# A change to a kernel

A Trainium2 kernel in Tile. Each change is traced through the code before it is run; then its result is given, and at the end why.

## The inputs

From the reference program:

~~~python
D_MODEL = 1024
BATCH = 1
SEQ = 256
DEPTH = 1
D_MIX = D_MODEL
HG_WIDTH = D_MIX // 2
HG_DK = 128
HG_DV = 128
HG_HEADS = HG_WIDTH // HG_DV
HG_CHUNK = 64
NSA_WIDTH = D_MIX - HG_WIDTH
NSA_DH = 64
NSA_HEADS = NSA_WIDTH // NSA_DH
NSA_KV_HEADS = 2
NSA_GROUP = NSA_HEADS // NSA_KV_HEADS
CMP_LEN = 32
CMP_STRIDE = 16
SLC_LEN = 64
SLC_TOPK = 16
WIN = 512
Q_BLOCK = 128
PLE_DIM = 256
PEER_HEADS = 8
PEER_NKEYS = 128
PEER_N = PEER_NKEYS * PEER_NKEYS
PEER_DKEY = 256
PEER_TOPK = 16
PEER_TOKEN_BLOCK = 128
EPS = 1e-6
KV_WIDTH = NSA_KV_HEADS * NSA_DH
SPLIT_SIZES = (HG_WIDTH, HG_WIDTH, HG_WIDTH, HG_WIDTH, NSA_WIDTH,
               KV_WIDTH, KV_WIDTH, KV_WIDTH, KV_WIDTH, KV_WIDTH, KV_WIDTH, 3 * NSA_HEADS)
SPLIT_POINTS = tuple(int(v) for v in np.cumsum(SPLIT_SIZES)[:-1])
D_IN = int(sum(SPLIT_SIZES))
DEPTH_2 = 2
GRID_W = 64
CTX_LEN = 256
N_MIXERS = 4
HEAD_DIM = 64
ROPE_THETA = 10000.0
NA_HEADS = 16
NA_WIN_H = 8
NA_WIN_W = 16
GQA_HEADS = 16
SWA_HEADS = 16
def setup_inputs(seed=0):
    out = dict(first_inputs(seed))
    for name, value in second_inputs(seed + 1).items():
        if name != "x":
            out[name + "_2"] = value
    return out
def setup_inputs(seed=0):
    import zlib
    import numpy as np
    out = dict(_drawn_inputs(seed))
    spreads = {}
    factors = {'hg_lb_logits': 5.987,
     'hg_out_norm': 4.235,
     'nsa_q_norm': 3.884,
     'nsa_k_norm': 4.191,
     'cmp_pe': 2.918,
     'nsa_out_norm': 3.095,
     'ffn_norm': 2.823,
     'ple_gate_norm': 8.0,
     'ada_b_2': 3.045,
     'norm_mix_2': 8.0,
     'norm_ffn_2': 8.0,
     'norm_final_2': 2.718,
     'na_rpb_2': 8.0,
     'gqa_q_gain_2': 8.0,
     'gqa_k_gain_2': 8.0}
    for name, (base, spread) in spreads.items():
        noise = np.random.default_rng([zlib.crc32(name.encode()), seed]).standard_normal(out[name].shape)
        drawn = base * np.exp(spread * noise) if base else spread * noise
        out[name] = __import__('jax').numpy.asarray(drawn.astype(out[name].dtype))
    for name, factor in factors.items():
        out[name] = (out[name] * factor).astype(out[name].dtype)
    return out
~~~

## The kernel

This version passes the check below. Parts that the changes do not touch are left out, as marked.

~~~python
import math
from contextlib import ExitStack, contextmanager
import numpy as np
import concourse.bass as bass
import concourse.tile as tile
from concourse import mybir
from concourse._compat import with_exitstack
import concourse._compat as _compat
def _warn_once_fixed(msg, *args, **kwargs):
    kwargs.pop("level", None)
    pass
_compat.warn_once_per_call_stack = _warn_once_fixed
# ... lines 13 to 18 left out
FT = mybir.dt.float32
FR = mybir.dt.float32r
# ... lines 21 to 24 left out
OP = mybir.AluOpType
AX = mybir.AxisListType
PSUM = bass.MemoryType.PSUM
T = 256
D = 1024
KT = 8
EPS = 1e-6
BIG = 1e30
NADA = 32
AEV = 1
EARLY = 110
# ... lines 36 to 42 stand in the diff
E1 = 3
H1 = 3
S1 = 3
S2 = 0
C1 = 1
C2 = 2
ADA_BUFS = 4
HID = 2816
FTL = HID // 128
(G_MIX, G_FFN, G_PLE, G_NM0, G_NM1, G_NF0, G_NF1) = range(7)
class K:
# ... lines 54 to 61 stand in the diff
            kw["reuse_waits"] = "tile"
        return ctx.enter_context(self.tc.tile_pool(name=name, bufs=bufs, **kw))
    def uid(self, s):
        self.n += 1
        return f"{s}_{self.n}"
    def t(self, pool, shape, dt, tag, bufs=None):
        kw = {} if bufs is None else {"bufs": bufs}
        return pool.tile(shape, dt, name=self.uid(tag), tag=tag, **kw)
# ... lines 70 to 74 left out
    def dump(self, name, ap, dst=None):
        if name in self.dbg:
            o = self.dbg[name]
            self.nc.sync.dma_start(o if dst is None else dst(o), ap)
    def wload(self, src, shape=None, sub=None):
        nc = self.nc
        n = 1024 if shape is None else int(np.prod(shape))
        raw = self.t(self.wraw, [128, 1024], FT, "wraw")
        view = raw[:, :n]
        if shape is not None:
            names = " ".join("abc"[:len(shape)])
            view = view.rearrange(f"p ({names}) -> p {names}", **dict(zip("abc", shape)))
        nc.sync.dma_start(view, src)
        hi = self.t(self.whi, [128, 1024], FR, "whi")
        lo = self.t(self.wlo, [128, 1024], FR, "wlo")
        nc.scalar.activation(hi[:, :n], raw[:, :n], AF.Copy)
        (sub or nc.vector).tensor_sub(lo[:, :n], raw[:, :n], hi[:, :n].bitcast(FT))
        return hi, lo
    def psum(self, ctx, **banks):
        self.banks = banks
        self.pp = self.pool(ctx, self.uid("psum"), 1, PSUM)
        self.turn = dict(rot=0, acc=0)
    def bank(self, tag):
        return self.t(self.pp, [128, 512], FT, tag, self.banks[tag])
    def turns(self, tag, of):
        if tag in self.banks:
            return self.bank(tag)
        self.turn[tag] += 1
        return self.bank(of[self.turn[tag] % 2])
    def rot(self):
        return self.turns("rot", ("s", "pj"))
    def acc(self):
        return self.turns("acc", ("pt", "po"))
    def mm3(self, ps, a, b, first, last):
        mm = self.nc.tensor.matmul
        mm(ps, a[0], b[0], start=first, stop=False)
        mm(ps, a[0], b[1], start=False, stop=False)
        mm(ps, a[1], b[0], start=False, stop=last)
    def stat_cols(self, w, c0, x, N, ps, m=128):
        hi, lo = self.wunit(w, c0)
        self.stat_unit(hi, lo, x, N, ps)
# ... lines 116 to 130 stand in the diff
            if u < len(units) - tail:
                for k, a, b in ks:
                    for x, ps in zip(xs, pss):
                        self.mm3(ps[:, :n], x(k), (a, b), k == 0, k == kt - 1)
            else:
                held += ks
            if self.every and u % self.every == self.every - 1:
                self.ada_step()
        for i, (x, ps) in enumerate(zip(xs, pss)):
            for k, a, b in held:
                self.mm3(ps[:, :n], x(k), (a, b), k == 0, k == kt - 1)
            if done:
# ... lines 143 to 149 stand in the diff
        n = groups * width
        if groups == 1:
            nc.scalar.activation(sq[:, :n], src, AF.Square, accum_out=ss[:, 0:1])
        else:
            nc.scalar.activation(sq[:, :n], src, AF.Square)
            nc.vector.reduce_sum(ss[:, :groups], sq[:, :n].rearrange("p (g w) -> p g w", g=groups), axis=AX.X)
        ms = self.t(self.small, [128, 32], FT, "st")
# ... lines 157 to 163 stand in the diff
        nc = self.nc
        xn = []
        for h in hs:
            y = self.t(self.tmp, [128, 1024], FT, "xn", bufs=2)
            r = self.rstd(h[:], junk=y)
# ... lines 169 to 175 stand in the diff
                    nc.tensor.transpose(ps[:, j * 256 + i * 128:j * 256 + i * 128 + 128],
                                        xn[i][:, k * 128:(k + 1) * 128], self.ident[:])
            for j in range(2):
                k = 2 * k2 + j
                p = ps[:, j * 256:(j + 1) * 256]
                hi, lo = x[0][:, k, off:off + 256], x[1][:, k, off:off + 256]
                if shift is None:
                    nc.scalar.activation(hi, p, AF.Copy, scale=gain[:, k:k + 1])
                    nc.vector.scalar_tensor_tensor(lo, p, gain[:, k:k + 1], hi.bitcast(FT),
                                                   op0=OP.mult, op1=OP.subtract)
                else:
                    if k % 8 in NORM_ACT:
                        nc.scalar.activation(p, p, AF.Identity, scale=gain[:, k:k + 1], bias=shift[:, k:k + 1])
                    else:
                        nc.vector.tensor_scalar(p, p, gain[:, k:k + 1], shift[:, k:k + 1], op0=OP.mult, op1=OP.add)
                    nc.scalar.activation(hi, p, AF.Copy)
                    nc.vector.tensor_sub(lo, p, hi.bitcast(FT))
    def bcast_row(self, pool, src, n, tag, bufs=None):
        t = self.t(pool, [128, n], FT, tag, bufs)
        self.nc.sync.dma_start(t[:], bass.AP(tensor=src.tensor, offset=src.offset, ap=[[0, 128], [1, n]]))
        return t
    def mixer(self):
        nc, d, tc = self.nc, self.d, self.tc
        with ExitStack() as ctx:
# ... lines 200 to 203 left out
            W = self.pool(ctx, "mixw", 1)
# ... lines 205 to 215 left out
            xs = [lambda k, i=i: (x[0][:, k, i * 128:(i + 1) * 128], x[1][:, k, i * 128:(i + 1) * 128])
# ... lines 217 to 238 left out
            kv2, gates = [], []
# ... lines 240 to 277 left out
            key = self.t(P, [128, 4, T], FT, "key")
# ... lines 279 to 314 left out
            for k2 in range(KT // 2):
# ... lines 316 to 320 left out
                hi = mT[0][:, 2 * k2:2 * k2 + 2].rearrange("p a b -> p (a b)")
                lo = mT[1][:, 2 * k2:2 * k2 + 2].rearrange("p a b -> p (a b)")
                nc.scalar.activation(hi, ps[:], AF.Copy)
                nc.vector.tensor_sub(lo, ps[:], hi.bitcast(FT))
            xs = [lambda k, i=i: (mT[0][:, k, i * 128:(i + 1) * 128], mT[1][:, k, i * 128:(i + 1) * 128])
# ... lines 326 to 336 left out
    def hgrn(self, P, W, cbm, forget, key, query, logf, vi, sg, mixed):
        nc = self.nc
        G = self.t(P, [128, 4, T], FT, "G")
        ones = self.t(P, [128, 1], FT, "ones")
# ... lines 341 to 362 left out
        q1, k1, q_in, k_in = ex
# ... lines 364 to 379 left out
        for c in range(3):
            pr, b = divmod(c, 2)
            rows = slice(b * 64, b * 64 + 64)
# ... lines 383 to 394 left out
        for pr in range(2):
            self.ada_step(H1)
            po = self.rot()
            for h in range(4):
                o = po[:, h * 128:h * 128 + 128]
                nc.tensor.matmul(o, aT[:, pr, h], vi[pr][:, h * 128:h * 128 + 128], start=(h == 0), stop=False,
                                 skip_group_check=True)
                for b in range(2):
# ... lines 403 to 405 left out
                    nc.tensor.matmul(po[b * 64:b * 64 + 64, h * 128:h * 128 + 128],
                                     q_in[:, h, c * 64:c * 64 + 64], S[c][:, h, :], start=False, stop=(h == 3),
                                     skip_group_check=True)
# ... lines 409 to 416 left out
    def nsa(self, P, W, kg, dm, cdm, cw1, cw2, cpe, kcg, nsn, qn, kv1, kv2, gates, mixed):
        nc = self.nc
        ident = self.ident
# ... lines 420 to 429 left out
        KTl = self.t(P, [128, 2, T], FT, "KTl")
# ... lines 431 to 437 left out
        ps = self.bank("nsa")
# ... lines 439 to 443 left out
        ps = self.bank("nsa")
# ... lines 445 to 448 left out
        st = self.t(P, [128, 2, 2, 128], FT, "cst")
        for g in range(2):
            for par in range(2):
                src = ps[g * 64:g * 64 + 64].rearrange("p (k t b) -> p k t b", k=2, b=2)[:, :, :, par]
# ... lines 453 to 456 left out
        for kind in range(2):
            ph = self.bank("nsa")
            for j in range(16):
                src = st[:, kind, :, j:j + 8 * 14 + 1:8]
# ... lines 461 to 466 left out
            pb = self.t(self.small, [128, 32], FT, "st")
# ... lines 468 to 490 left out
        pt = self.bank("nsa")
        nc.tensor.transpose(pt[:, :15], kcn[:15].rearrange("p g d -> p (g d)"), ident[:15, :15])
        nc.vector.tensor_copy(kcT[:, :15], pt[:, :15])
        for i in range(2):
            nk = (i + 1) * 128
# ... lines 496 to 549 left out
            po = self.bank("nsa")
            for h in range(8):
# ... lines 552 to 561 left out
                PT = self.t(W, [128, 4, 128], FT, "PT", bufs=2)
# ... lines 563 to 586 left out
    def peer(self):
        nc, d = self.nc, self.d
        with ExitStack() as ctx:
# ... lines 590 to 597 left out
            def u_tile():
# ... lines 599 to 602 left out
                hi, lo = self.wload(d["uT"][e], sub=nc.gpsimd if POOL_U[0] <= e < POOL_U[1] and e % 5 else None)
# ... lines 604 to 612 left out
            with ExitStack() as cx:
                Q = self.pool(cx, "topk", 1)
# ... lines 615 to 690 left out
            for t0 in range(0, T, 4):
                A = self.t(P, [128, 4, 128], FT, "A", bufs=2)
# ... lines 693 to 703 left out
                pv = ps[:].rearrange("p (t e) -> p t e", t=4)
# ... lines 705 to 716 left out
            for e in range(128):
# ... lines 718 to 725 left out
                hi, lo = self.wload(d["v"][:, e])
# ... lines 727 to 740 left out
        for layer in range(2):
# ... lines 742 to 763 left out
        for _ in range(n):
# ... lines 765 to 775 left out
        ps = self.bank("ada" if "ada" in self.banks else "po")
# ... lines 777 to 783 left out
    def mod(self, layer, stream, j):
        m = self.mcol[:, layer, stream]
        return m[:, 8 + 24 * j:16 + 24 * j], m[:, 24 * j:24 * j + 8]
    def gate_row(self, pool, layer, stream, j, tag):
        return self.bcast_row(pool, self.md2[layer, stream, 2048 + 3072 * j:3072 + 3072 * j], 1024, tag)
    def ple(self):
        nc, d = self.nc, self.d
        with ExitStack() as ctx:
# ... lines 792 to 798 left out
            xs = self.rows(self.x, 2)
            pxs = self.rows(px, 2)
            for n in range(2):
                pp = [self.bank("po") for _ in range(2)]
                self.move_cols(d["ple_proj"], n * 512, 512, pxs, pp, kt=2)
                pg = [self.bank("pt") for _ in range(2)]
                self.move_cols(d["ple_gate_w"], n * 512, 512, xs, pg, tail=TAIL * n)
                for i in range(2):
                    s = self.t(P, [128, 512], FT, "sig", bufs=2)
# ... lines 808 to 813 left out
    def rows(self, x, n, off=0):
        return [lambda k, i=i: (x[0][:, k, off + i * 128:off + i * 128 + 128],
                                x[1][:, k, off + i * 128:off + i * 128 + 128]) for i in range(n)]
    def residual(self, pool, w, kt, rows, streams, gates, banks, then):
        nc = self.nc
        hs = [h for t, _ in streams for h in t]
        for n in range(2):
            pss = [self.bank(b) for b in banks[n]]
            def done(i):
                y = self.t(pool, [128, 512], FT, "resid", bufs=2)
                nc.vector.tensor_mul(y[:], pss[i][:], gates[i // 2][:, n * 512:n * 512 + 512])
                hh = hs[i][:, n * 512:n * 512 + 512]
                nc.vector.tensor_add(hh, hh, y[:])
                if n and i % 2:
# ... lines 828 to 834 stand in the diff
        w_in, w_out = d["ffn_w_in"][layer], d["ffn_w_out"][layer]
        x = self.x
        with ExitStack() as ctx:
# ... lines 838 to 852 stand in the diff
                    hi, lo = self.wunit(w_in, units[len(pss)])
                    self.stat_unit(hi, lo, x, N, ps[:, :N])
                    pss.append(ps)
                pa, pg = pss[2 * f:2 * f + 2]
                a = self.t(P, [128, 512], FT, "act", bufs=2)
                nc.scalar.activation(a[:, :N], pa[:, :N], AF.Silu)
                nc.vector.tensor_mul(a[:, :N], a[:, :N], pg[:, :N])
                nc.scalar.activation(H[0][:, f], a[:, :N], AF.Copy)
                nc.vector.tensor_sub(H[1][:, f], a[:, :N], H[0][:, f].bitcast(FT))
            rows = [r for _, s in streams for r in self.rows(H, 2, 256 * s)]
            gates = [self.gate_row(P, layer, s, 1, f"gate{s}") for _, s in streams]
            self.residual(P, w_out, FTL, rows, streams, gates, [("pt", "po") * len(streams)] * 2, then)
    def split(self, hi, lo, ps, scale=None):
        nc = self.nc
        if scale is None:
            nc.scalar.activation(hi, ps, AF.Copy)
            nc.vector.tensor_sub(lo, ps, hi.bitcast(FT))
# ... lines 870 to 903 stand in the diff
        x = self.x
        with ExitStack() as ctx:
            P = self.pool(ctx, "na", 1)
            oT = (self.t(P, [128, KT, 512], FR, "oThi"), self.t(P, [128, KT, 512], FR, "oTlo"))
            with ExitStack() as cx:
                X = self.pool(cx, "nax", 1)
                V = (self.t(X, [128, 4, D], FR, "Vhi"), self.t(X, [128, 4, D], FR, "Vlo"))
                def values(s, n, bank):
                    pss = [self.bank(bank) for _ in range(2)]
                    self.move_cols(w, 2048 + n * 512, 512, self.rows(x, 2, 256 * s), pss)
                    c = slice(n * 512, n * 512 + 512)
                    for i in range(2):
                        self.split(V[0][:, 2 * s + i, c], V[1][:, 2 * s + i, c], pss[i][:])
                with self.priority(self.early):
                    self.norm_t(self.hc, x, 256, *self.mod(0, 1, 0), bank="s")
                values(1, 0, "pj")
                self.ple()
                values(1, 1, "s")
                self.norm_t(self.h, x, 0, *self.mod(0, 0, 0), bank="pt")
# ... lines 923 to 961 stand in the diff
        with ExitStack() as ctx:
            P = self.pool(ctx, "gqa", 1)
            oT = (self.t(P, [128, KT, T], FR, "oThi"), self.t(P, [128, KT, T], FR, "oTlo"))
# ... lines 965 to 975 stand in the diff
                nc.sync.dma_start(rope[:], d["rope"])
                gr = [self.bcast_row(A, d["gqa_gain"][j], 64, f"gain{j}") for j in range(4)]
                tab = self.t(A, [128, 2, 2, 2, 64], FT, "tab")
                for j in range(2):
# ... lines 980 to 998 stand in the diff
                for i in range(4):
                    self.split(V[0][:, i], V[1][:, i], pss[i][:, 256:])
                    r = self.rstd(pss[i][:, :256], 4, 64)
                    y = self.t(A, [128, 256], FT, f"kn{i}")
                    y3 = y[:].rearrange("p (h w) -> p h w", h=4)
                    nc.vector.tensor_tensor(y3, pss[i][:, :256].rearrange("p (h w) -> p h w", h=4),
                                            r[:, :4].unsqueeze(2).to_broadcast([128, 4, 64]), op=OP.mult)
                    if i < 2:
                        nc.vector.tensor_tensor(y3, y3, gr[2][:].unsqueeze(1).to_broadcast([128, 4, 64]), op=OP.mult)
                    else:
                        a, b = rotate(y3, None, 4, 1, i - 2)
                        nc.vector.tensor_add(y[:], a[:, :256], b[:, :256])
                    kn.append(y)
                for m in range(2):
                    ps = self.bank("pt")
# ... lines 1014 to 1055 stand in the diff
        with ExitStack() as ctx:
            P = self.pool(ctx, "fin", 1)
            nf = self.bcast_row(P, d["norm_final"], 1024, "nf")
            for i in range(2):
                o = self.t(P, [128, D], FT, "o", bufs=2)
                r = self.rstd(self.h[i][:], junk=o)
                nc.vector.scalar_tensor_tensor(o[:], self.h[i][:], r[:, 0:1], nf[:], op0=OP.mult, op1=OP.mult)
                nc.sync.dma_start(self.out[0, i * 128:(i + 1) * 128], o[:])
    def setup(self):
# ... lines 1065 to 1069 left out
        self.small = self.pool(ctx, "small", 8)
        self.h = []
        for i in range(2):
            h = self.t(self.consts, [128, D], FT, f"h{i}")
            nc.sync.dma_start(h[:], d["x"][i * 128:(i + 1) * 128])
            self.h.append(h)
        self.ident = self.t(self.consts, [128, 128], FT, "ident")
        nc.sync.dma_start(self.ident[:], d["ident"])
        dram = self.pool(ctx, "dram", 1, bass.MemoryType.DRAM)
        self.md = self.t(dram, [2, 2, 6 * D], FT, "md")
# ... lines 1080 to 1104 left out
def layouts(inp):
    a = {k: np.asarray(v) for k, v in inp.items()}
    f = np.float32
    C = np.ascontiguousarray
# ... lines 1109 to 1118 left out
    kn = a["nsa_k_norm"][0]
# ... lines 1120 to 1136 left out
    o["dm"], o["cdm"] = dm, cdm.reshape(128, 2, 2, 128)
    o["cw1"] = C(a["cmp_w1"][0].reshape(2, 16, 128, 64).transpose(2, 0, 1, 3))
    o["cw2"] = C(a["cmp_w2"][0].transpose(1, 0, 2))
    o["wq"] = a["peer_wq"][0]
    o["keysT"] = C(a["peer_keys"][0].reshape(16, 128, 128).transpose(2, 0, 1))
    o["uT"] = C(a["peer_u"][0].reshape(128, 128, 8, 128).transpose(1, 3, 2, 0)).reshape(128, 128, 1024)
    o["v"] = a["peer_v"][0].reshape(128, 128, 1024)
    o["iota"] = np.broadcast_to(np.arange(128, dtype=f), (128, 128)).copy()
    o["pT"] = C(a["p"][0, 0].T.reshape(2, 128, T).transpose(1, 0, 2))
    o["ple_proj"], o["ple_gate_w"] = a["ple_proj"][0], a["ple_gate_w"][0]
    o["ctx"] = a["ctx_2"][0]
    o["cc"] = C(np.stack([a["c_2"][0], a["c_ctx_2"]], 1).reshape(8, 128, 2).transpose(1, 0, 2))
    o["ada_w"] = a["ada_w_2"]
    o["ada_b"] = a["ada_b_2"].reshape(2, 48, 128)
    o["ffn_w_in"], o["ffn_w_out"] = a["ffn_w_in_2"], a["ffn_w_out_2"]
    o["na_w_qkv"], o["na_w_o"] = a["na_w_qkv_2"][0], a["na_w_o_2"][0]
    o["gqa_w_qkv"], o["gqa_w_o"] = a["gqa_w_qkv_2"][0], a["gqa_w_o_2"][0]
    o["norm_final"] = a["norm_final_2"]
    qr, qc = np.arange(256)[:, None] // 64, np.arange(256)[:, None] % 64
    kr, kc = np.arange(256)[None] // 64, np.arange(256)[None] % 64
    start = np.clip(qc - 8, 0, 48)
# ... lines 1158 to 1164 stand in the diff
    rope = np.zeros((T, 2, 2, 2, 16), f)
    for x, pos in enumerate((tt // 64, tt % 64)):
        ang = pos.astype(f)[:, None] * inv
        for y in range(2):
            rope[:, 0, x, y] = np.cos(ang)
            rope[:, 1, x, y] = np.sin(ang) * (-1 if y == 0 else 1)
    o["rope"] = C(rope.reshape(2, 128, 2, 64).transpose(1, 0, 2, 3))
    sw = lambda v: C(v.reshape(2, 2, 16)[:, ::-1]).reshape(64)
    gq, gk = a["gqa_q_gain_2"][0], a["gqa_k_gain_2"][0]
    o["gqa_gain"] = np.stack([gq, sw(gq), gk, sw(gk)])
    o["cpe"] = C(a["cmp_pe"][0].reshape(2, 16, 128).transpose(2, 0, 1))
    return o
@with_exitstack
def build(ctx, tc, d, out, dbg=None, stage=99):
    K(ctx, tc, d, out, dbg or {}).run(stage)
# ... lines 1180 to 1193 left out
~~~

## The check

Each version is built for the chip and then run in the instruction-level simulator with its race detector on. The run must end, and the outputs must be finite and agree with the reference within bounds. A version can fail by a data race, a semaphore race, a deadlock, NaN or inf, wrong values, a read of memory that it has not written, or a refusal by the build. The simulator fills memory that was never written with NaN and refuses most reads of bytes that still belong to an earlier tile. Tile gives a tile its slot at its first write; tiles of one tag take their slots in the order in which the code first writes them, while other ready work may be reordered; a deadlock over slots is found when the kernel is built. The race detector takes semaphore waits and drains, with what follows from them, as order. Queue order serves between TensorE's matmuls and transposes, except in the row-tile case below; on another engine it does not order a compute instruction's write after an earlier compute instruction's read, whatever the distance. It also counts as data races, when nothing orders them, two engines on one PSUM bank and 32-partition quadrant, reads included; two matmuls from different row tiles of one tiling mode into one bank and quadrant; and two Pool instructions in which different Q7 cores both read or both write the same 16 partitions, the cores being counted from each operand's start partition. A wait on an engine's compute instruction covers its earlier compute instructions. Most reads of SBUF or PSUM bytes last written under another tensor's name are refused, padding included.

## Change 1, to the kernel above

~~~diff
--- before.py
+++ after.py
@@ -36,7 +36,26 @@
 POOL_U = (32, 64)
 NORM_ACT = (1, 4, 6)
 TAIL = 3
-SUBS = "vvv"
+DGE = "p"
+OLO = "p"
+DGB = 2
+LAG_N = (3, 2)
+LAG_G = (3, 3)
+PB_N = 4
+PROJ = 6
+TWICE = "a"
+WIDE = 6
+SC_N = "va"
+SC_G = "va"
+PB_G = 4
+AHEAD = 2
+SUB_Q = ("v", "v")
+SUB_KV = ("vp", "pv")
+TURN = (3, 5)
+ROPE = "vpv"
+ROPE_Q = ("vpv", "vpv")
+ROPE_Z = "vv"
+SUBS = "pvv"
 SQRT = "sqrt_and_others"
 NA_O = ("pj pj s s".split(), "pt pt po po".split())
 GQA_O = ("pj pj".split(), "s s".split())
@@ -54,8 +73,11 @@
     def __init__(self, ctx, tc, d, out, dbg):
         self.ctx, self.tc, self.nc, self.d, self.out, self.dbg = ctx, tc, tc.nc, d, out, dbg
         self.n = 0
+        self.subs = [self.nc.gpsimd if c == "p" else self.nc.vector for c in SUBS]
         self.every = 0
         self.ada_keep = 48 - NADA
+    def eng(self, c):
+        return self.nc.gpsimd if c == "p" else self.nc.vector
     def pool(self, ctx, name, bufs, space=None):
         kw = {} if space is None else {"space": space}
         if space is None:
@@ -116,15 +138,19 @@
     def wunit(self, w, c0, sub=None):
         return self.wload(w[:, c0:c0 + 128].rearrange("(k p) n -> p k n", p=128), (KT, 128), sub)
     def stat_unit(self, hi, lo, x, N, ps):
+        self.stat_units([(hi, lo)], x, 0, N, [ps])
+    def stat_units(self, ws, x, c0, N, pss):
         for k in range(KT):
             s = slice(k * 128, k * 128 + 128)
-            self.mm3(ps, (hi[:, s], lo[:, s]), (x[0][:, k, :N], x[1][:, k, :N]), k == 0, k == KT - 1)
-    def move_cols(self, w, c0, n, xs, pss, kt=KT, tail=0, preload=None, done=None):
+            for (hi, lo), ps in zip(ws, pss):
+                self.mm3(ps, (hi[:, s], lo[:, s]), (x[0][:, k, c0:c0 + N], x[1][:, k, c0:c0 + N]), k == 0, k == KT - 1)
+    def move_cols(self, w, c0, n, xs, pss, kt=KT, tail=0, preload=None, done=None, subs="v"):
         step = 2 if n > 256 else 4
         units = [(k0, min(step, kt - k0)) for k0 in range(0, kt, step)]
         held = []
         for u, (k0, kk) in enumerate(units):
-            hi, lo = self.wload(w[k0 * 128:(k0 + kk) * 128, c0:c0 + n].rearrange("(k p) n -> p k n", p=128), (kk, n))
+            hi, lo = self.wload(w[k0 * 128:(k0 + kk) * 128, c0:c0 + n].rearrange("(k p) n -> p k n", p=128), (kk, n),
+                                self.eng(subs[u % len(subs)]))
             if u == 0 and preload:
                 self.preload(preload)
             ks = [(k0 + j, hi[:, j * n:j * n + n], lo[:, j * n:j * n + n]) for j in range(kk)]
@@ -143,7 +169,7 @@
                 done(i)
     def preload(self, name):
         self.tc.keep_in_program_order(self.nc.scalar.preload_act_table_set(name))
-    def rstd(self, src, groups=1, width=D, junk=None):
+    def rstd(self, src, groups=1, width=D, junk=None, keep=None):
         nc = self.nc
         sq = self.t(self.tmp, [128, 1024], FT, "sq") if junk is None else junk
         ss = self.t(self.small, [128, 32], FT, "st")
@@ -157,7 +183,7 @@
         nc.vector.tensor_scalar(ms[:, :groups], ss[:, :groups], 1.0 / width, EPS, op0=OP.mult, op1=OP.add)
         sd = self.t(self.small, [128, 32], FT, "st")
         nc.scalar.activation(sd[:, :groups], ms[:, :groups], AF.Sqrt)
-        r = self.t(self.small, [128, 32], FT, "st")
+        r = self.t(self.small, [128, 32], FT, "st") if keep is None else keep
         nc.vector.reciprocal(r[:, :groups], sd[:, :groups])
         return r
     def norm_t(self, hs, x, off, gain, shift=None, bank=None):
@@ -169,7 +195,7 @@
             nc.vector.tensor_scalar(y[:], h[:], r[:, 0:1], None, op0=OP.mult)
             xn.append(y)
         for k2 in range(KT // 2):
-            ps = self.bank(bank) if bank else self.rot()
+            ps = self.acc() if bank == "acc" else self.bank(bank) if bank else self.rot()
             for j in range(2):
                 k = 2 * k2 + j
                 for i in range(2):
@@ -828,7 +854,14 @@
                     then(*streams[i // 2])
             self.move_cols(w, n * 512, 512, rows, pss, kt=kt, tail=TAIL * n, preload=SQRT if n else None, done=done)
     def norm_mod(self, layer, j):
-        return lambda hs, s: self.norm_t(hs, self.x, 256 * s, *self.mod(layer, s, j))
+        return lambda hs, s: self.norm_t(hs, self.x, 256 * s, *self.mod(layer, s, j), bank=None if s else "acc")
+    def ffn_start(self, layer):
+        w_in = self.d["ffn_w_in"][layer]
+        self.ws = [self.wunit(w_in, c, sub) for c, sub in zip((0, HID, 128), self.subs)]
+        self.wps = [self.rot() for _ in self.ws]
+    def ffn_first(self, s):
+        c = slice(256 * s, 256 * s + 256)
+        self.stat_units(self.ws, self.x, 256 * s, 256, [ps[:, c] for ps in self.wps])
     def ffn(self, layer, streams, then):
         nc, d = self.nc, self.d
         N = 256 * len(streams)
@@ -838,15 +871,8 @@
             P = self.pool(ctx, f"ffnh{layer}", 1)
             H = (self.t(P, [128, FTL, N], FR, "Hhi"), self.t(P, [128, FTL, N], FR, "Hlo"))
             units = [c for f in range(FTL) for c in (f * 128, HID + f * 128)]
-            pss = []
-            subs = [nc.gpsimd if c == "p" else nc.vector for c in SUBS]
-            first = 3 if len(streams) > 1 else 0
-            ws = [self.wunit(w_in, c, sub) for c, sub in zip(units[:first], subs)]
-            pss = [self.rot() for _ in range(first)]
-            for _, s in streams if first else ():
-                c = slice(256 * s, 256 * s + 256)
-                for (hi, lo), ps in zip(ws, pss):
-                    self.stat_unit(hi, lo, (x[0][:, :, c], x[1][:, :, c]), 256, ps[:, c])
+            self.ffn_first(0)
+            pss = self.wps
             for f in range(FTL):
                 while len(pss) < 2 * f + 2:
                     ps = self.rot()
@@ -870,34 +896,84 @@
         else:
             nc.scalar.activation(hi, ps, AF.Copy, scale=scale)
             nc.vector.scalar_tensor_tensor(lo, ps, scale, hi.bitcast(FT), op0=OP.mult, op1=OP.subtract)
-    def heads(self, pool, q, k, v, out, nk, bias=None):
+    def stack(self, x, ps, scale=None):
+        nc = self.nc
+        for b in range(2):
+            r, o = slice(64 * b, 64 * b + 64), slice(64 - 64 * b, 128 - 64 * b)
+            if scale is None:
+                nc.scalar.activation(x[b][r], ps[r], AF.Copy)
+                nc.vector.tensor_sub(x[b][o], ps[r], x[b][r].bitcast(FT))
+            else:
+                nc.scalar.activation(x[b][r], ps[r], AF.Copy, scale=scale)
+                nc.vector.scalar_tensor_tensor(x[b][o], ps[r], scale, x[b][r].bitcast(FT),
+                                               op0=OP.mult, op1=OP.subtract)
+    def twice(self, x, lo, ps):
+        nc = self.nc
+        for b in range(2):
+            r, o = slice(64 * b, 64 * b + 64), slice(64 - 64 * b, 128 - 64 * b)
+            nc.scalar.activation(x[b][r], ps[r], AF.Copy)
+            if TWICE == "p":
+                nc.gpsimd.tensor_copy(x[b][o], x[b][r])
+            elif TWICE == "a":
+                nc.scalar.activation(x[b][o], ps[r], AF.Copy)
+            else:
+                nc.sync.dma_start(x[b][o], x[b][r])
+            nc.vector.tensor_sub(lo[r], ps[r], x[b][r].bitcast(FT))
+    def heads(self, pool, group, q, k, v, out, nk, first, last, bias=None, wide=False, scale=SC_N, pb=PB_N, ones=None, lag=LAG_N):
         nc = self.nc
         nkt = nk // 128
-        PT = (self.t(pool, [128, 4, T], FR, "PTh", bufs=2), self.t(pool, [128, 4, T], FR, "PTl", bufs=2))
-        for i in range(2):
+        PT, p_, dg = [], {}, []
+        def scores(i):
             s = slice(i * 128, i * 128 + 128)
-            ps = self.bank("s")
-            self.mm3(ps[:, :nk], (q[0][:, s], q[1][:, s]), k, True, True)
+            ps = self.rot() if wide else self.bank("s")
+            (q0, q1), (k0, k1) = q(), k()
+            nc.tensor.matmul(ps[:, :nk], q0[:, s], k0, start=True, stop=False)
+            nc.tensor.matmul(ps[:, :nk], q1[:, s], k1, start=False, stop=True)
             if bias is not None:
-                nc.vector.tensor_add(ps[:, :256], ps[:, :256], bias[:, i])
+                nc.vector.tensor_add(ps[:, :256], ps[:, :256], bias()[:, i])
             st = self.t(self.small, [128, 32], FT, "st")
             nc.vector.tensor_reduce(st[:, 0:1], ps[:, :nk], AX.X, OP.max, negate=True)
-            p = self.t(pool, [128, 512], FT, "P", bufs=4)
+            p = p_[i] = self.t(pool, [128, 512], FT, "P", bufs=pb)
             nc.scalar.activation(p[:, :nk], ps[:, :nk], AF.Exp, bias=st[:, 0:1], accum_out=st[:, 1:2])
             nc.vector.reciprocal(st[:, 2:3], st[:, 1:2])
-            if i:
+            if ones is not None:
+                if not i:
+                    dg.append(self.t(pool, [128, 2, 128], FT, "dg", bufs=DGB))
+                self.eng(DGE).tensor_scalar(dg[0][:, i], self.ident[:], st[:, 2:3], None, op0=OP.mult)
+            elif scale[i] == "a":
                 nc.scalar.activation(p[:, :nk], p[:, :nk], AF.Copy, scale=st[:, 2:3])
             else:
                 nc.vector.tensor_scalar(p[:, :nk], p[:, :nk], st[:, 2:3], None, op0=OP.mult)
+        def turn(i):
+            s = slice(i * 128, i * 128 + 128)
+            p = p_[i]
+            if not PT:
+                PT.extend(self.t(pool, [128, 4, T], FR, tag, bufs=2) for tag in ("PTh", "PTl"))
             pt = self.bank("pt")
             for kt in range(nkt):
                 nc.tensor.transpose(pt[:, kt * 128:kt * 128 + 128], p[:, kt * 128:kt * 128 + 128], self.ident[:])
             v3 = pt[:, :nk].rearrange("p (k q) -> p k q", k=nkt)
             self.split(PT[0][:, :nkt, s], PT[1][:, :nkt, s], v3)
-        po = self.bank("po")
-        for kt in range(nkt):
-            self.mm3(po[:64, :T], v(kt), (PT[0][:, kt], PT[1][:, kt]), kt == 0, kt == nkt - 1)
-        self.split(out[0], out[1], po[:64, :T])
+        def values():
+            if first:
+                group.append(self.bank("po"))
+            for kt in range(nkt):
+                self.mm3(out(group[-1]), v(kt), (PT[0][:, kt], PT[1][:, kt]), first and kt == 0,
+                         bool(last) and kt == nkt - 1)
+            if ones is not None:
+                for i in range(2):
+                    c = 256 + 128 * i
+                    nc.tensor.matmul(group[-1][:64, c:c + 128], ones[:], dg[0][:, i],
+                                     start=True, stop=True, skip_group_check=True)
+            if last:
+                last(group.pop())
+        return [(0, lambda: scores(0)), (lag[0], lambda: turn(0)), (1, lambda: scores(1)),
+                (1 + lag[0], lambda: turn(1)), (1 + lag[0] + lag[1], values)]
+    def interleave(self, heads, others):
+        todo = [(at, -1, j, f) for j, (at, f) in enumerate(others)]
+        todo += [(2 * n + at, n, j, f) for n, parts in enumerate(heads) for j, (at, f) in enumerate(parts)]
+        for _, _, _, f in sorted(todo, key=lambda x: x[:3]):
+            f()
     def na(self):
         nc, d = self.nc, self.d
         w = d["na_w_qkv"]
@@ -923,39 +999,61 @@
                 values(0, 0, "po")
                 values(0, 1, "pt")
                 A = self.pool(cx, "naa", 1)
-                for p in range(8):
-                    Q = (self.t(A, [128, 512], FR, "Qh", bufs=2), self.t(A, [128, 512], FR, "Ql", bufs=2))
-                    Kt = (self.t(A, [128, 512], FR, "Kh", bufs=2), self.t(A, [128, 512], FR, "Kl", bufs=2))
+                parts, group = {}, []
+                def project(p):
+                    Q = [self.t(A, [128, 512], FR, f"Q{b}", bufs=2) for b in range(2)]
+                    Kt = [self.t(A, [128, 512], FR, f"K{b}", bufs=2) for b in range(2)]
+                    Kl = self.t(A, [128, 512], FR, "Kl", bufs=2)
                     ps = self.bank("pj")
                     self.stat_cols(w, p * 128, x, 512, ps[:])
-                    self.split(Q[0][:], Q[1][:], ps[:], 0.125)
+                    self.stack(Q, ps, 0.125)
                     ps = self.bank("pj")
                     self.stat_cols(w, 1024 + p * 128, x, 512, ps[:])
-                    self.split(Kt[0][:], Kt[1][:], ps[:])
-                    for b in range(2):
-                        h = 2 * p + b
-                        r = slice(64 * b, 64 * b + 64)
-                        c = slice(64 * h, 64 * h + 64)
-                        bias = self.t(A, [128, 2, 256], FT, "bias", bufs=2)
-                        nc.sync.dma_start(bias[:], d["na_bias"][h])
-                        self.heads(A, (Q[0][r, :256], Q[1][r, :256]), (Kt[0][r], Kt[1][r]),
-                                   lambda kt: (V[0][:, kt, c], V[1][:, kt, c]),
-                                   (oT[0][r, p, :256], oT[1][r, p, :256]), 512, bias)
-                        self.heads(A, (Q[0][r, 256:], Q[1][r, 256:]), (Kt[0][r, 256:], Kt[1][r, 256:]),
-                                   lambda kt: (V[0][:, 2 + kt, c], V[1][:, 2 + kt, c]),
-                                   (oT[0][r, p, 256:], oT[1][r, p, 256:]), 256)
+                    self.twice(Kt, Kl, ps)
+                    bias = self.t(self.ntmp, [128, 1024], FT, "xn", bufs=2)[:].rearrange("p (b i k) -> p b i k", b=2, i=2)
+                    nc.sync.dma_start(bias, d["na_bias"][p])
+                    parts[p] = Q, Kt, Kl, bias
+                def head(p, b, s):
+                    h = 2 * p + b
+                    r = slice(64 * b, 64 * b + 64)
+                    c = slice(64 * h, 64 * h + 64)
+                    j, n = slice(256 * s, 256 * s + 256), slice(256 * s, 512)
+                    get = lambda: parts[p]
+                    def done(po):
+                        self.split(oT[0][r, p, j], oT[1][r, p, j], po[:64, :T])
+                    return self.heads(A, group, lambda: (get()[0][b][:, j], get()[0][b][r, j]),
+                                      lambda: (get()[1][b][:, n], get()[2][r, n]),
+                                      lambda kt: (V[0][:, 2 * s + kt, c], V[1][:, 2 * s + kt, c]),
+                                      lambda po: po[:64, :T], 512 - 256 * s,
+                                      True, done, None if s else lambda: get()[3][:, b])
+                self.interleave([head(p, b, s) for p in range(8) for b in range(2) for s in range(2)],
+                                [(max(8 * p - PROJ, 0), lambda p=p: project(p)) for p in range(8)])
             R = self.pool(ctx, "nar", 1)
             streams = [(self.hc, 1), (self.h, 0)]
             gates = [self.gate_row(R, 0, s, 0, f"g1{s}") for _, s in streams]
-            self.residual(R, d["na_w_o"], KT, self.rows(oT, 2, 256) + self.rows(oT, 2), streams, gates, NA_O,
-                          self.norm_mod(0, 1))
+            norm = self.norm_mod(0, 1)
+            def then(hs, s):
+                if s == 0:
+                    self.ffn_start(0)
+                    self.ffn_first(1)
+                norm(hs, s)
+            self.residual(R, d["na_w_o"], KT, self.rows(oT, 2, 256) + self.rows(oT, 2), streams, gates, NA_O, then)
         for i in range(2):
             self.dump("h4_0", self.h[i][:], lambda o: o[i * 128:(i + 1) * 128])
             self.dump("hc4", self.hc[i][:], lambda o: o[i * 128:(i + 1) * 128])
-        self.ffn(0, streams, self.norm_mod(1, 0))
+        norm = self.norm_mod(1, 0)
+        def then(hs, s):
+            if s == 0:
+                self.kv = self.gqa_kv(1, "pj")
+            norm(hs, s)
+        self.ffn(0, streams, then)
         for i in range(2):
             self.dump("h5_0", self.h[i][:], lambda o: o[i * 128:(i + 1) * 128])
             self.dump("hc", self.hc[i][:], lambda o: o[i * 128:(i + 1) * 128])
+    def gqa_kv(self, s, bank):
+        pss = [self.bank(bank) for _ in range(2)]
+        self.move_cols(self.d["gqa_w_qkv"], 1024, 512, self.rows(self.x, 2, 256 * s), pss, subs=SUB_KV[s])
+        return pss
     def gqa(self):
         nc, d = self.nc, self.d
         w = d["gqa_w_qkv"]
@@ -965,11 +1063,7 @@
             x = self.x
             with ExitStack() as cx:
                 self.tmp = self.ntmp
-                kv = []
-                for s, bank in ((1, "pj"), (0, "s")):
-                    pss = [self.bank(bank) for _ in range(2)]
-                    self.move_cols(w, 1024, 512, self.rows(x, 2, 256 * s), pss)
-                    kv += pss
+                kv = self.kv + self.gqa_kv(0, "s")
                 self.tmp = self.pool(cx, "gqat2", 1)
                 A = self.pool(cx, "gqaa", 1)
                 rope = self.t(A, [128, 2, 2, 64], FT, "rope")
@@ -980,19 +1074,20 @@
                     for cs in range(2):
                         nc.vector.tensor_tensor(tab[:, j, :, cs], rope[:, :, cs],
                                                 gr[2 * j + cs][:].unsqueeze(1).to_broadcast([128, 2, 64]), op=OP.mult)
-                def rotate(y, out, n, j, i):
+                def rotate(y, out, n, j, i, on=ROPE):
                     t2 = self.t(A, [128, 512], FT, "rt", bufs=2)
-                    nc.vector.tensor_tensor(t2[:, :n * 64].rearrange("p (h w) -> p h w", h=n), y,
+                    self.eng(on[0]).tensor_tensor(t2[:, :n * 64].rearrange("p (h w) -> p h w", h=n), y,
                                             tab[:, j, i, 0].unsqueeze(1).to_broadcast([128, n, 64]), op=OP.mult)
                     t3 = self.t(A, [128, 512], FT, "rt2", bufs=2)
                     y5 = y.rearrange("p h (a b c) -> p h a b c", a=2, b=2)
                     o5 = t3[:, :n * 64].rearrange("p (h a b c) -> p h a b c", h=n, a=2, b=2)
                     s4 = tab[:, j, i, 1].rearrange("p (a b c) -> p a b c", a=2, b=2)
                     for b in range(2):
-                        nc.vector.tensor_tensor(o5[:, :, :, b], y5[:, :, :, 1 - b],
+                        self.eng(on[1 + b]).tensor_tensor(o5[:, :, :, b], y5[:, :, :, 1 - b],
                                                 s4[:, :, b].unsqueeze(1).to_broadcast([128, n, 2, 16]), op=OP.mult)
                     return t2, t3
-                KTt = (self.t(A, [128, 2, 512], FR, "KTh"), self.t(A, [128, 2, 512], FR, "KTl"))
+                KTt = [self.t(A, [128, 2, 512], FR, f"KT{g}") for g in range(2)]
+                KTl = self.t(A, [128, 2, 512], FR, "KTl")
                 V = (self.t(A, [128, 4, 256], FR, "Vhi"), self.t(A, [128, 4, 256], FR, "Vlo"))
                 pss = kv
                 kn = []
@@ -1014,42 +1109,66 @@
                     for i in range(4):
                         nc.tensor.transpose(ps[:, i * 128:i * 128 + 128], kn[i][:, m * 128:m * 128 + 128],
                                             self.ident[:])
-                    self.split(KTt[0][:, m], KTt[1][:, m], ps[:])
-                Q = (self.t(A, [128, 2, 4, T], FR, "Qh"), self.t(A, [128, 2, 4, T], FR, "Ql"))
-                for m in range(2):
-                    pss = [self.bank("pj") for _ in range(2)]
-                    self.move_cols(w, m * 512, 512, self.rows(x, 2), pss)
-                    for i in range(2):
-                        r = self.rstd(pss[i][:], 8, 64)
-                        y = self.t(A, [128, 512], FT, "qy", bufs=2)
-                        y3 = y[:].rearrange("p (h w) -> p h w", h=8)
-                        nc.vector.tensor_tensor(y3, pss[i][:].rearrange("p (h w) -> p h w", h=8),
-                                                r[:, :8].unsqueeze(2).to_broadcast([128, 8, 64]), op=OP.mult)
-                        a, b = rotate(y3, None, 8, 0, i)
-                        z = self.t(A, [128, 512], FT, "qz", bufs=2)
-                        for g in range(2):
-                            nc.vector.tensor_add(
-                                z[:].rearrange("p (r g w) -> p g r w", r=4, g=2)[:, g],
-                                a[:, g * 256:g * 256 + 256].rearrange("p (r w) -> p r w", r=4),
-                                b[:, g * 256:g * 256 + 256].rearrange("p (r w) -> p r w", r=4))
-                        ps = self.bank("pt")
-                        for r_ in range(4):
-                            nc.tensor.transpose(ps[:, r_ * 128:r_ * 128 + 128], z[:, r_ * 128:r_ * 128 + 128],
-                                                self.ident[:])
-                        s = slice(i * 128, i * 128 + 128)
-                        self.split(Q[0][:, m, :, s], Q[1][:, m, :, s], ps[:].rearrange("p (r t) -> p r t", r=4), 0.125)
-                for h in range(16):
+                    self.twice([k[:, m] for k in KTt], KTl[:, m], ps)
+                Q = [self.t(A, [128, 2, 4, T], FR, f"Q{g}") for g in range(2)]
+                def queries(m, bank):
+                    pss = [self.bank(bank) for _ in range(2)]
+                    self.move_cols(w, m * 512, 512, self.rows(x, 2), pss, subs=SUB_Q[m])
+                    return pss
+                def turned(m, i, src, r):
+                    y = self.t(A, [128, 512], FT, "qy", bufs=2)
+                    y3 = y[:].rearrange("p (h w) -> p h w", h=8)
+                    nc.vector.tensor_tensor(y3, src[:].rearrange("p (h w) -> p h w", h=8),
+                                            r[:, :8].unsqueeze(2).to_broadcast([128, 8, 64]), op=OP.mult)
+                    a, b = rotate(y3, None, 8, 0, i, ROPE_Q[m])
+                    z = y
+                    for g in range(2):
+                        self.eng(ROPE_Z[m]).tensor_add(
+                            z[:].rearrange("p (r g w) -> p g r w", r=4, g=2)[:, g],
+                            a[:, g * 256:g * 256 + 256].rearrange("p (r w) -> p r w", r=4),
+                            b[:, g * 256:g * 256 + 256].rearrange("p (r w) -> p r w", r=4))
+                    ps = self.bank("pt")
+                    for r_ in range(4):
+                        nc.tensor.transpose(ps[:, r_ * 128:r_ * 128 + 128], z[:, r_ * 128:r_ * 128 + 128],
+                                            self.ident[:])
+                    s = slice(i * 128, i * 128 + 128)
+                    self.stack([q[:, m, :, s] for q in Q], ps[:].rearrange("p (r t) -> p r t", r=4), 0.125)
+                def head(h):
                     m, g, r_ = h // 8, (h // 4) % 2, h % 4
                     rows = slice(64 * g, 64 * g + 64)
+                    ro = slice(64 * (h % 2), 64 * (h % 2) + 64)
                     c = slice((h // 4) * 64, (h // 4) * 64 + 64)
-                    ro = slice(64 * (h % 2), 64 * (h % 2) + 64)
-                    self.heads(A, (Q[0][rows, m, r_], Q[1][rows, m, r_]), (KTt[0][rows, m], KTt[1][rows, m]),
+                    def done(po):
+                        y = self.t(A, [128, T], FT, f"kn{h // 2 % 4}")
+                        nc.scalar.activation(y[ro], po[:64, T:], AF.Copy)
+                        nc.vector.tensor_mul(y[ro], y[ro], po[:64, :T])
+                        nc.scalar.activation(oT[0][ro, h // 2], y[ro], AF.Copy)
+                        self.eng(OLO).tensor_sub(oT[1][ro, h // 2], y[ro], oT[0][ro, h // 2].bitcast(FT))
+                    return self.heads(A, group, lambda: (Q[g][:, m, r_], Q[g][rows, m, r_]), lambda: (KTt[g][:, m], KTl[rows, m]),
                                lambda kt: (V[0][:, kt, c], V[1][:, kt, c]),
-                               (oT[0][ro, h // 2], oT[1][ro, h // 2]), 512)
+                               lambda po: po[:64, :T], 512, True, done, wide=h >= WIDE, scale=SC_G, pb=PB_G,
+                               ones=ones, lag=LAG_G)
+                first = queries(0, "po")
+                for i in range(2):
+                    turned(0, i, first[i], self.rstd(first[i][:], 8, 64))
+                later, group = {}, []
+                ones = self.t(A, [128, 64], FT, "ones")
+                nc.vector.memset(ones[:], 1.0)
+                def project():
+                    later["q"] = queries(1, "pj")
+                    later["r"] = [self.rstd(ps[:], 8, 64, keep=self.t(A, [128, 32], FT, f"r{i}"))
+                                  for i, ps in enumerate(later["q"])]
+                self.interleave([head(h) for h in range(16)],
+                                [(2 * AHEAD, project)]
+                                + [(2 * h, lambda i=i: turned(1, i, later["q"][i], later["r"][i])) for i, h in enumerate(TURN)])
             R = self.pool(ctx, "gqar", 1)
             gates = [self.gate_row(R, 1, 0, 0, "g1")]
             self.tmp = self.ntmp
-            self.residual(R, d["gqa_w_o"], KT, self.rows(oT, 2), [(self.h, 0)], gates, GQA_O, self.norm_mod(1, 1))
+            norm = self.norm_mod(1, 1)
+            def then(hs, s):
+                self.ffn_start(1)
+                norm(hs, s)
+            self.residual(R, d["gqa_w_o"], KT, self.rows(oT, 2), [(self.h, 0)], gates, GQA_O, then)
         for i in range(2):
             self.dump("h4_1", self.h[i][:], lambda o: o[i * 128:(i + 1) * 128])
         self.ffn(1, [(self.h, 0)], lambda *_: None)
@@ -1158,7 +1277,7 @@
     inside = (kc >= start) & (kc < start + 16)
     pad = np.concatenate([a["na_rpb_2"][0].reshape(16, -1), np.full((16, 1), -BIG, f)], 1)
     at = np.where(inside, (kr - qr + 7) * 31 + np.clip(kc - qc + 15, 0, 30), 15 * 31)
-    o["na_bias"] = C(pad[:, at].reshape(16, 2, 128, 256).transpose(0, 2, 1, 3))
+    o["na_bias"] = C(pad[:, at].reshape(8, 2, 2, 128, 256).transpose(0, 3, 1, 2, 4))
     half = 32
     inv = (f(1.0) / (f(10000.0) ** (np.arange(0, half, 2, dtype=f) / f(half)))).astype(f)
     tt = np.arange(T)
~~~

### Trace

1. Hunks in order.
- Constants: new knobs (DGB=2, LAG_N=(3,2), LAG_G=(3,3), PROJ=6, WIDE=6, AHEAD=2, TURN=(3,5)); SUBS becomes "pvv".
- `__init__`/`eng`: an engine choice, Pool or Vector.
- `stat_units`, `move_cols`: k is outermost over several banks; the lo subtraction may run on Pool.
- `rstd(keep=)`; `norm_t` gains bank "acc" (tags pt/po).
- `ffn_start`/`ffn_first`: three weight units and three rot banks are taken inside the preceding residual.
- `stack`, `twice`, `heads`, `interleave`: K=128 packed score operands, and five timed parts per head.
- `na`: tags Q0, Q1, K0, K1, Kl; the bias moves into tag xn of ntmp.
- `gqa`: KT0, KT1, KTl, Q0, Q1, dg, ones, r0, r1; kn tags reused as output scratch.
- `layouts`: na_bias becomes [8,128,2,2,256].

2. Do the packed scores still compute the same product? `stack` puts hi of ps[r] in x[b][r] and lo in x[b][o]. `twice` puts K hi in both halves of x[b]. The first matmul (K=128) therefore gives qhi·khi + qlo·khi. The second, `q1`=Q[b][r] with Kl[r], gives qhi·klo. These are exactly mm3's three terms. All 128 rows of Q and K are written: r by Scalar, o by Vector (Q) or Scalar (K). Kl[r] is written for b=0 and b=1, so every row of it is filled.

3. Engine rules there: `scalar_tensor_tensor(x[b][o], ps[r], scale, x[b][r])` has one PSUM and one SBUF input. The Trainium skill's VectorE page ties the quadrant hang to two SBUF inputs, and this has one. Pool receives only raw/hi, rope operands, ident/st and y/oT, all SBUF.

4. Row tiles: a K=128 matmul and then a K=64 one at rows 64–127 accumulate in one bank. The race is named for different row tiles of one tiling mode. A full-height tile and a 64-row tile are two modes. Between heads, the bank returns only after Exp has read it. No race follows.

5. Bias: `reshape(8,2,2,128,256).transpose(0,3,1,2,4)` gives [p, partition, b, i, k]. The view "p (b i k)" has 1024 elements, and `bias()[:, i]` is [128,256]. The values match the former [h] layout, with h=2p+b.

6. NA schedule. project(0) is at 0, project(1) at 2, project(2) at 10. Head n starts at 2n: scores 2n and 2n+1, turns 2n+3 and 2n+4, values 2n+6. Pair p is last read by scores at 8p+7; the third Q, K and xn tiles come at 8p+10, so two buffers serve. P: at time t, the turn of t-3 sorts before the scores at t, leaving 3 live of 4. PT: turn0(n+2) at 2n+7 follows values(n) at 2n+6. `parts[p]` is set before head scores because n=-1 sorts first. That `self.ntmp` exists by then rests on omitted lines.

7. GQA slots. values(n) is at 2n+7 and turn0(n+2) also at 2n+7; the smaller n sorts first, so two PT suffice. dg is first written at 2n, and dg(n+2) at 2n+4, before values(n) in the code, with only two buffers. Does that deadlock? dg(n+2) waits for the ones-matmuls of values(n). Those need dg(n), PT(n), V and a po bank, none of which needs dg(n+2). The st tiles kept waiting are (n+2,0), (n+2,1) and (n+3,0), three of eight. Other ready work may pass the Pool write, so no cycle is formed.

8. GQA banks. queries(0) holds po,po until turned(0), before any head takes po. queries(1) at time 4 takes pj,pj and frees them by the turns at 6 and 10. Wide scores start at head 6, time 12. Head 8, time 16, is the first to read Q with m=1. All ordered.

9. Normalisation: P is unnormalised. `ones.T @ dg` puts 1/sum of query q in all 64 rows at column 256+128i+q. Its `start=True` clears bits, not data, as the Trainium skill's PSUM page says. The value group has already finished, and the i=0 columns stay intact. `done` copies po[:64,T:] to y[ro] and multiplies by po[:64,:T], one PSUM input. Only y[ro] is written and read.

10. `z = y`: rotate has already moved y into t2/t3 on all engines; the adds overwrite y afterwards, a tracked write after read. The head order (r g w) agrees with Q[g][:, m, r_].

11. FFN start. In NA's last `then` (i=3) the held matmuls are already issued, so ws takes three weight buffers as the old code did. wps takes three of s/pj; norm uses pt/po. ffn_first(1) reads x columns 256:512, normed at i=1. ffn_first(0) later restarts columns 0:256, clearing bits of a finished group. Units 0, HID, 128 match `units[:3]`. After ffn 0, kv takes pj,pj while norm uses acc; gqa then adds s,s. In gqa's residual, s,s are read before wps is first written.

12. Space: NA adds Kl-sized 4 KiB and drops 4 KiB of bias. GQA adds 4 KiB of KT, 2 KiB of dg and about 0.5 KiB, and drops 4 KiB of qz. The total cannot be formed.

13. Pool partitions: `tensor_sub(oT[1][ro], ...)` for odd heads starts at partition 64, while dg writes start at 0 over 128. Counted from the start, core 0 serves 64–79 in one and core 4 in the other. dg(h+1) is not waited on by OLO(h)'s chain, which reaches only dg(h). Is this a race? The bytes are disjoint: oT[1]/y/oT[0] against dg/ident/st. Where bytes are shared, Tile orders them. If the detector counts partitions without regard to bytes, this pair would be caught; as an access to the same memory it is not. This stays the main doubt.

14. Weighing: operands, layouts, banks and slot orders close. The riskiest new access on dependencies is dg with two buffers, closed by values(n) not needing dg(n+2). The one open doubt is Pool partition overlap in the odd-head subtraction, which would be a data race. The forecast is a pass with that reservation.

Verdict before the run: it passes the check (chance of passing: 66 in 100).

### Result

The version passed the check.

## Why change 1 passed

A near version read memory that it had not written, or went out of bounds:

~~~text
RuntimeError: Attempt to read data for sbuf tensor Q0_2963_16971 (id: 2343) accessed memory that's potentially conflicting with
  - Hlo_2593_14420 (line 91, id: 2036)
~~~

From that version to this one:

~~~diff
--- before.py
+++ after.py
@@ -1149,4 +1149,7 @@
                                lambda po: po[:64, :T], 512, True, done, wide=h >= WIDE, scale=SC_G, pb=PB_G,
                                ones=ones, lag=LAG_G)
+                first = queries(0, "po")
+                for i in range(2):
+                    turned(0, i, first[i], self.rstd(first[i][:], 8, 64))
                 later, group = {}, []
                 ones = self.t(A, [128, 64], FT, "ones")
~~~

Every GQA head reads from one half of `Q[g]`, chosen by `m`. The half at stake is `m = 0`. Heads 0 to 7 have `m = h // 8 = 0`, and their scores read `Q[g][:, m, r_]` from time 0 of `interleave`. The interleaved `turned` calls fill only `m = 1`, at times 6 and 10; head 8 first reads that half at time 16.

So `m = 0` must be filled before the scores of head 0. These lines do it, ahead of `interleave`:

`first = queries(0, "po")`
`turned(0, i, first[i], self.rstd(first[i][:], 8, 64))`

For i = 0 and 1, `stack` writes `Q[g][:, 0, :, s]` on all 128 rows and both 128-column halves.

The near version differs only by lacking these lines. Head 0 there reads `Q[0][:, 0, 0]` with no write before it. The message names `Q0_2963_16971` as read and `Hlo_2593_14420` as what those bytes may still hold; `Hlo` is the lo half of the FFN hidden tile. It does not name the reading instruction; the score matmul of head 0 is the likely one.

The deciding rule is the check's refusal of reads of bytes that still belong to an earlier tile, seen in the message. The producer order comes from the code.

On a chip. No chip run of this version is shown, and a pass in the simulator leaves that open.

The trace in hindsight. Step 8 comes nearest to deciding it: it places `turned(0)` before any head and head 8, at time 16, after the turns at 6 and 10. It argues from the `po` banks, though, and never says that these calls are the only writers of the `m = 0` half. Step 2 shows that one `stack` call fills all 128 rows; that the calls for i = 0 and 1 together fill both column halves is left unsaid.

Step 6 leaves `self.ntmp` to omitted lines, step 12 forms no space total, and the bank claims of steps 8 and 11 use counts that are not printed. For this check the result closes those and the slot doubt of step 7. Step 13's Pool pair drew no report; by the check's rule disjoint bytes do not excuse it, so something orders the two, but the run does not show what.

To carry over. When a projection is split so that one half is filled inside an interleaved schedule and the other before it, list for each index of the shared tile the call that writes it, and check that this call precedes the first head that reads that index.
